# A change to a kernel

A Trainium2 kernel in Tile. Each change is traced through the code before it is run; then its result is given, and at the end why.

## The inputs

From the reference program:

~~~python
D_MODEL = 1024
BATCH = 1
SEQ = 256
DEPTH = 1
CHUNK = 64
N_META = 16
BLOCK = math.gcd(N_META, CHUNK)
N_MIXERS = 2
N_LAYERS_A = (DEPTH + N_MIXERS - 1) // N_MIXERS
N_LAYERS_B = DEPTH // N_MIXERS
EPS = 1e-6
D_FF = 2816
A_HEADS = 8
A_DK = D_MODEL // 2 // A_HEADS
A_DV = D_MODEL // A_HEADS
A_CONV = 4
A_QK = A_HEADS * A_DK
A_V = A_HEADS * A_DV
A_COLS = 2 * A_QK + 2 * A_V + 2 * A_HEADS
B_HEADS = 8
B_DK = 128
B_DV = D_MODEL // B_HEADS
B_F = B_HEADS * B_DK
B_I = B_HEADS * B_DV
B_COLS = 2 * B_F + 2 * B_I
DEPTH_2 = 2
N_A_LAYERS = DEPTH_2 // 2
N_B_LAYERS = DEPTH_2 - N_A_LAYERS
NEG_INF = -1e30
GDN_QK_HEADS = 8
GDN_V_HEADS = 16
GDN_HEAD_DIM = 128
GDN_QK_DIM = GDN_QK_HEADS * GDN_HEAD_DIM
GDN_V_DIM = GDN_V_HEADS * GDN_HEAD_DIM
GDN_CONV_DIM = 2 * GDN_QK_DIM + GDN_V_DIM
GDN_IN_DIM = GDN_CONV_DIM + GDN_V_DIM + 2 * GDN_V_HEADS
GDN_CONV_WIDTH = 4
GDN_CHUNK = 64
SWA_Q_HEADS = 16
SWA_KV_HEADS = 4
SWA_GROUP = SWA_Q_HEADS // SWA_KV_HEADS
SWA_WINDOW = 128
def setup_inputs(seed=0):
    out = dict(first_inputs(seed))
    for name, value in second_inputs(seed + 1).items():
        if name != "x":
            out[name + "_2"] = value
    return out
def setup_inputs(seed=0):
    import zlib
    import numpy as np
    out = dict(_drawn_inputs(seed))
    spreads = {}
    factors = {'a_conv_b': 3.451,
     'a_norm_w_2': 4.205,
     'a_out_norm_w_2': 6.774,
     'kv_norm_w_2': 8.0,
     'b_norm_w_2': 8.0,
     'b_sinks_2': 197.091,
     'ffn_norm_w_2': 4.184,
     'ffn_conv_b_2': 4.063,
     'final_norm_w_2': 22.533,
     'rel_bias_table_2': 3.201}
    for name, (base, spread) in spreads.items():
        noise = np.random.default_rng([zlib.crc32(name.encode()), seed]).standard_normal(out[name].shape)
        drawn = base * np.exp(spread * noise) if base else spread * noise
        out[name] = jnp.asarray(drawn.astype(out[name].dtype))
    for name, factor in factors.items():
        out[name] = (out[name] * factor).astype(out[name].dtype)
    return out
~~~

## The kernel

This version passes the check below. Parts that the changes do not touch are left out, as marked.

~~~python
import math
from contextlib import ExitStack, contextmanager
import numpy as np
import concourse.bass as bass
import concourse.tile as tile
from concourse import mybir
from concourse._compat import with_exitstack
F32 = mybir.dt.float32
F32R = mybir.dt.float32r
I32 = mybir.dt.int32
AF = mybir.ActivationFunctionType
ALU = mybir.AluOpType
AX = mybir.AxisListType
PSUM = bass.MemoryType.PSUM
DRAM = bass.MemoryType.DRAM
D = 1024
KD = 8
NM = 16
SEQ = 256
TT = NM + SEQ
KF = 22
EPS = 1e-6
NEG = -1e30
G_COL = 0
AC_W = 96
AC_B = AC_W + 32
GC_W = AC_B + 8
FC_W = GC_W + 128
FC_B = FC_W + 2 * 132
# ... lines 30 to 36 stand in the diff
K_TRI = 128
K_ML = 256
NKC = 512
class Weave:
    def __init__(self, pe, dve):
        self.pe, self.fill_dve = pe, dve
        self.now = self.dve = self.block = self.pool = 0.0
        self.done, self.fillers, self.chains, self.active, self.delayed = set(), [], [], [], []
        self.free = [0.0] * 8
    def mark(self, *name):
        self.done.add(name)
    def work(self, d, after=0.0):
        self.dve = max(self.dve, self.now + after) + d
        return self.dve
    def later(self, gen, t):
        self.delayed.append([t, gen])
    def gate(self, depth):
        while self.now < self.free[-depth]:
            yield self.free[-depth]
    def step(self):
        while self.fillers:
            try:
                r = next(self.fillers[0])
            except StopIteration:
                self.fillers.pop(0)
                return True
            self.block = 1e9
            if r is None:
                self.now += self.pe
                self.work(self.fill_dve)
                return True
            if isinstance(r, float):
                self.block = r
            return False
        self.block = 1e9
        return False
    def advance(self, c, pool):
        try:
            cost, lat, d = next(c[1])
            self.now += cost
            c[0] = (self.work(d) if d else self.now) + lat
        except StopIteration:
            pool.remove(c)
    def need(self, name):
        while name not in self.done:
            ready = [c for c in self.delayed if c[0] <= self.now]
            if ready:
                self.advance(ready[0], self.delayed)
            elif not self.step():
                self.now = min([c[0] for c in self.delayed] + [self.block])
    def run(self, conc):
        while self.chains or self.active or self.delayed or self.fillers:
            for c in list(self.chains):
                if len(self.active) < conc and all(d in self.done for d in c[0]):
                    self.active.append([self.now, c[1]])
                    self.chains.remove(c)
            pick = None
            for pool in (self.delayed, self.active):
                for c in pool:
                    if pick is None and c[0] <= self.now:
                        pick = (c, pool)
            if pick is not None:
                self.advance(*pick)
            elif not self.step():
                self.now = min([c[0] for c in self.delayed + self.active] + [self.block])
@with_exitstack
def stack_kernel(ctx, tc, w, xt, cols, rows, gw, baw, rel, kc, kb, out):
    nc = tc.nc
    V, S, P_, T_ = nc.vector, nc.scalar, nc.gpsimd, nc.tensor
    const = ctx.enter_context(tc.tile_pool(name="const", bufs=1))
    wraw = ctx.enter_context(tc.tile_pool(name="wraw", bufs=4))
    wspl = ctx.enter_context(tc.tile_pool(name="wspl", bufs=5))
# ... lines 109 to 120 left out
    def after(first, then):
        tc.add_manual_dep(then.ins, first.ins.name,
                          mybir.DependencyInfo(mybir.DependencyClass.NoSync, mybir.DependencyReason.DATA),
                          reason="order")
    lastw, lastmm = [None], [None]
# ... lines 126 to 130 left out
    def load_half(u, raw=None):
        if raw is None:
            raw = whole.get(u)
            if raw is None:
                raw = wraw.tile([128, 1024], F32, name="raw", tag="raw")
            lastw[0] = nc.sync.dma_start(out=raw, in_=w[u // 2, :, (u % 2) * 1024:(u % 2) * 1024 + 1024])
# ... lines 137 to 140 left out
        hi = pool.tile([128, 1024], F32R, name="whi", tag="whi")
        lo = pool.tile([128, 1024], F32R, name="wlo", tag="wlo")
        for c in ((0, 512), (512, 1024)):
            S.copy(hi[:, c[0]:c[1]], raw[:, c[0]:c[1]])
# ... lines 145 to 149 left out
    def more_weights(first, tiles):
        with tc.tile_pool(name="wx", bufs=3) as pool:
            state["extra"], state["end"] = pool, (first + tiles) // 8
            yield
# ... lines 154 to 163 left out
    def wtile(base, i):
        t = base + i
        hf = t // 8
        u = hf
# ... lines 168 to 171 left out
        ahead(hf, u)
        hi, lo, _ = state["half"][hf]
# ... lines 174 to 182 left out
    raw0 = wraw.tile([128, 1024], F32, name="raw", tag="raw")
# ... lines 184 to 189 left out
        raws.append(wraw.tile([128, 1024], F32, name="raw", tag="raw"))
# ... lines 191 to 202 left out
    S.activation(out=dm0, in_=epsc[:, 0:1], func=AF.Silu)
# ... lines 204 to 245 left out
        V.tensor_scalar(out=t.bitcast(I32), in0=v.bitcast(I32), scalar1=1, scalar2=None,
                        op0=ALU.logical_shift_right)
        V.tensor_scalar(out=y.bitcast(I32), in0=t.bitcast(I32), scalar1=-1, scalar2=0x5f3759df,
                        op0=ALU.mult, op1=ALU.add)
# ... lines 250 to 255 left out
    def warm(ps, n, dep=None):
        for _ in range(n):
            ins = T_.matmul(ps[:, 0:128], ones, ones, start=True, stop=True)
            if dep is not None:
                after(dep, ins)
    class Norm:
# ... lines 262 to 266 left out
        def add(self, src, warm=True):
            a = self.acc[:, :self.T]
            if self.pe is not None:
                sq = wk.tile([128, TT], F32, name="sq", tag="sq", bufs=3)
                S.activation(out=sq[:, :self.T], in_=src, func=AF.Square)
# ... lines 272 to 275 left out
            elif self.n == 0:
                S.activation(out=a, in_=src, func=AF.Square)
            else:
                sq = wk.tile([128, TT], F32, name="sq", tag="sq", bufs=3)
                S.activation(out=sq[:, :self.T], in_=src, func=AF.Square)
# ... lines 281 to 288 left out
        def finish(self, half=False, act=True, fill=(0, 0)):
# ... lines 290 to 296 left out
            if pa is None:
                pa = ps_ax()
                for src in (self.acc, self.last):
                    for i, o in enumerate(offs):
                        ins = T_.matmul(pa[:, i:i + 1], src[:, o:o + 128], ones[:, 0:1],
                                        start=src is self.acc and i == 0, stop=src is self.last and i == n - 1)
                if fill[0]:
                    warm(pw, fill[0], ins)
# ... lines 305 to 314 left out
            for i, o in enumerate(offs):
                wd = NM if (T == TT and i == 0) else 128
                ins = T_.transpose(pb[:, o:o + wd], rt[:wd, i:i + 1].to_broadcast([wd, 128]), ident[:wd, :wd])
            if fill[1]:
                warm(pw, fill[1], ins)
            rb = wk.tile([128, TT], F32, name="rb", tag="rb", bufs=2)
            S.copy(rb[:, :T], pb[:, :T])
# ... lines 322 to 325 left out
        S.activation(out=xh[:, k, t0:], in_=hk, func=AF.Identity, scale=gcol(gi, k))
        V.scalar_tensor_tensor(out=xl[:, k, t0:], in0=hk, scalar=gcol(gi, k),
                               in1=xh[:, k, t0:].bitcast(F32), op0=ALU.mult, op1=ALU.subtract)
    def prep_full(k, gi, t0, rb):
# ... lines 330 to 332 left out
        V.scalar_tensor_tensor(out=xn[:, :T], in0=hk, scalar=gcol(gi, k), in1=rb[:, :T],
                               op0=ALU.mult, op1=ALU.mult)
        S.copy(xh[:, k, t0:], xn[:, :T])
        V.tensor_tensor(out=xl[:, k, t0:], in0=xn[:, :T], in1=xh[:, k, t0:].bitcast(F32), op=ALU.subtract)
# ... lines 337 to 341 left out
    def split(dh, dl, src):
        S.copy(dh, src)
        V.tensor_tensor(out=dl, in0=src, in1=dh.bitcast(F32), op=ALU.subtract)
    def down(base, kt, rhs, T, t0, post, fin, group=0, pss=None):
# ... lines 346 to 353 left out
        with tc.tile_pool(name="yg", bufs=1) as yp:
# ... lines 355 to 365 left out
    def ffn(base, T, t0, rb, conv, post, fin, group=4, gi=None):
        with tc.tile_pool(name="hid", bufs=1) as hp, more_weights(base, 66 * KD):
# ... lines 368 to 411 left out
    nc.gpsimd.dma_start(out=rowt, in_=bass.AP(tensor=rows.tensor, offset=rows.offset, ap=[[0, 128], [1, 64]]))
# ... lines 413 to 425 left out
    def lnsig(x, n, pool, dep=None):
        a = pool.tile([128, n], F32, name="lg_a")
        V.scalar_tensor_tensor(out=a, in0=x, scalar=-1.0, in1=x, op0=ALU.mult, op1=ALU.max)
        e = pool.tile([128, n], F32, name="lg_e")
        ins = S.activation(out=e, in_=a, func=AF.Exp, scale=-1.0)
        if dep is not None:
            after(dep, ins)
        V.tensor_scalar(out=a, in0=e, scalar1=2.0, scalar2=None, op0=ALU.add)
        V.reciprocal(a, a)
        y = pool.tile([128, n], F32, name="lg_y")
        V.tensor_tensor(out=y, in0=e, in1=a, op=ALU.mult)
        V.tensor_tensor(out=a, in0=y, in1=y, op=ALU.mult)
        V.tensor_scalar(out=e, in0=a, scalar1=1.0 / 17.0, scalar2=None, op0=ALU.mult)
        for d in (15, 13, 11, 9, 7, 5, 3):
            V.scalar_tensor_tensor(out=e, in0=e, scalar=1.0 / d, in1=a, op0=ALU.add, op1=ALU.mult)
        V.scalar_tensor_tensor(out=e, in0=e, scalar=1.0, in1=y, op0=ALU.add, op1=ALU.mult)
# ... lines 442 to 448 left out
    with tc.tile_pool(name="ml", bufs=1) as mp, tc.tile_pool(name="mw", bufs=2) as mq, more_weights(base, 32 * KD):
# ... lines 450 to 453 left out
        P_.memset(va[:, 0, :, 0:128], 0.0)
        P_.memset(va[:, :, :, 128:130], 1.0)
        wmt = [mp.tile([128, 256], F32, name=f"wm{i}") for i in range(4)]
        for t in wmt:
            P_.memset(t, 0.0)
# ... lines 459 to 474 left out
        def ev_v(m, ps):
# ... lines 476 to 481 left out
            S.copy(va[:, 1:3, m, 0:128], pt[:, 0:256].rearrange("p (a b) -> p a b", a=2))
            S.copy(va[:16, 0, m, 0:128], pt[:16, 256:384])
# ... lines 484 to 496 left out
        V.tensor_tensor(out=gr, in0=psg[:16, :TT], in1=rb[:16, :], op=ALU.mult)
# ... lines 498 to 502 left out
        V.tensor_tensor(out=g_sb, in0=pgt[:, 0:48].rearrange("p (a b) -> p a b", a=3),
                        in1=rowt[:, 0:16].unsqueeze(1).to_broadcast([128, 3, 16]), op=ALU.add)
# ... lines 505 to 509 left out
        V.tensor_scalar(out=fx, in0=fx, scalar1=0.0, scalar2=None, op0=ALU.min)
        V.scalar_tensor_tensor(out=lff, in0=lg, scalar=-2.0, in1=fx, op0=ALU.mult, op1=ALU.add)
# ... lines 512 to 523 left out
        V.scalar_tensor_tensor(out=G_[:16, 0, :], in0=psf[:16, 0:8], scalar=-1.0, in1=g_sb[:16, 0, 0:8],
                               op0=ALU.mult, op1=ALU.add)
        V.scalar_tensor_tensor(out=G_[:, 1:3, :], in0=psf[:, 8:24].rearrange("p (a b) -> p a b", a=2), scalar=-1.0,
                               in1=g_sb[:, 1:3, 0:8], op0=ALU.mult, op1=ALU.add)
# ... lines 528 to 536 left out
        V.tensor_tensor_scan(out=mt, data0=gt, data1=gt, initial=0.0, op0=ALU.max, op1=ALU.max)
# ... lines 538 to 545 left out
        def exp_after(ins):
            after(lastsilu[0], ins)
        def sc(hp):
# ... lines 549 to 551 left out
            for hd, pa in zip(hds, pas):
                for i in range(2):
                    T_.transpose(pa[:, i * 128:i * 128 + 128], M_[:, i, hd:hd + 1].to_broadcast([128, 128]), ident)
# ... lines 555 to 567 left out
                exp_after(S.activation(out=wx, in_=wx, func=AF.Exp, scale=-1.0))
                wm = wmt[hd % 4]
                exp_after(S.activation(out=wm[:16], in_=pa[:16, 0:256], func=AF.Exp, scale=-1.0, bias=G_[:16, 0, hd:hd + 1]))
                V.scalar_tensor_tensor(out=wm[:16], in0=pa[:16, 256:512], scalar=0.125, in1=wm[:16], op0=ALU.mult,
                                       op1=ALU.mult)
                V.scalar_tensor_tensor(out=wx, in0=pq[:, 0:384], scalar=0.125, in1=wx, op0=ALU.mult, op1=ALU.mult)
                wms[hd], wxs[hd] = wm, wx
        def num(hd):
            wm, wx = wms.pop(hd), wxs.pop(hd)
            pn = ps_mm()
            T_.matmul(pn[:, 0:130], wm[:, 0:128], va[:, 0, hd, :], start=True, stop=False)
            T_.matmul(pn[:, 0:130], wx[:, 0:128], va[:, 1, hd, :], start=False, stop=True)
            T_.matmul(pn[:, 256:386], wm[:, 128:256], va[:, 0, hd, :], start=True, stop=False)
            T_.matmul(pn[:, 256:386], wx[:, 128:256], va[:, 1, hd, :], start=False, stop=False)
            T_.matmul(pn[:, 256:386], wx[:, 256:384], va[:, 2, hd, :], start=False, stop=True)
            pnv = pn.rearrange("p (a b) -> p a b", a=2)
            dn = sm.tile([128, 2], F32, name="dn", tag="dn")
            V.tensor_copy(dn, pnv[:, :, 128])
            V.scalar_tensor_tensor(out=dn, in0=dn, scalar=-1.0, in1=dn, op0=ALU.mult, op1=ALU.max)
            V.scalar_tensor_tensor(out=dn, in0=dn, scalar=2.0, in1=em[:, :, hd], op0=ALU.mult, op1=ALU.max)
            V.reciprocal(dn, dn)
            hb = mq.tile([128, 2, 128], F32, name="hb", tag="hb")
            for i in range(2):
                S.activation(out=hb[:, i, :], in_=pnv[:, i, 0:128], func=AF.Copy, scale=dn[:, i:i + 1])
            pns[hd] = hb
        def fin_head(hd):
            hb = pns.pop(hd)
            pt = ps_ax()
            for i in range(2):
                T_.transpose(pt[:, i * 128:i * 128 + 128], hb[:, i, :], ident)
            y = mq.tile([128, 256], F32, name="my", tag="my")
            V.scalar_tensor_tensor(out=y, in0=ogs.pop(hd), scalar=1.0, in1=pt[:, 0:256], op0=ALU.add, op1=ALU.mult)
            split(hh[:, hd, :], hl[:, hd, :], y)
        def ogp(m):
            ps = proj_m(base, ogpos[m], KD, xrhs(NM), SEQ)
            t = wk.tile([128, TT], F32, name="ot", tag="fu0", bufs=3)
            V.tensor_tensor(out=t[:, :SEQ], in0=ps, in1=rb[:, NM:], op=ALU.mult)
            og = mq.tile([128, SEQ], F32, name="og", tag="og", bufs=6)
            S.activation(out=og, in_=t[:, :SEQ], func=AF.Tanh, scale=0.5)
            ogs[m] = og
        for i in range(4):
            kqp(4 + i)
            ogp(i)
        em = mp.tile([128, 2, 8], F32, name="em")
        V.tensor_tensor(out=em, in0=F_, in1=M_, op=ALU.add)
        exp_after(S.activation(out=em, in_=em, func=AF.Exp, scale=-1.0))
        V.tensor_scalar(out=em, in0=em, scalar1=2.0, scalar2=None, op0=ALU.mult)
        sc(0)
        for i in range(8):
            num(i)
            if i % 2 == 0:
                ogp(4 + i // 2)
                if i < 6:
                    sc(i // 2 + 1)
            if i:
                fin_head(i - 1)
        fin_head(7)
        base += 24 * KD
        down(base, 8, lambda k: (hh[:, k, :], hl[:, k, :]), SEQ, NM, (3, False), fin, group=4)
        base += 8 * KD
    _, rb = n2.finish()
# ... lines 629 to 635 stand in the diff
    gx_ = gvp.tile([128, 4096], F32, name="gx", tag="Vn")
    xg = gx_[:, 0:2048].rearrange("p (k t) -> p k t", k=KD)
    u0 = base // 8 + 66
    whole.update({u0: gx_[:, 2048:3072], u0 + 1: gx_[:, 3072:4096], u0 + 2: None, u0 + 3: None})
    def fin(m):
        S.activation(out=xg[:, m, :], in_=h[:, m, NM:], func=AF.Identity, scale=gcol(6, m))
        if m == 0:
            n3.append(Norm(SEQ, True))
        n3[0].add(h[:, m, NM:])
    ffn(base, SEQ, NM, rb, None, (5, True), fin)
    base += 66 * KD
    _, rb = n3[0].finish()
    n4 = Norm(SEQ)
    with tc.tile_pool(name="gd", bufs=1) as gp, tc.tile_pool(name="gw", bufs=2) as gq:
        def unit():
            return gp.tile([128, SEQ], F32, name="u1k", tag="u1k", bufs=55)
        def unit_r():
            return gp.tile([128, SEQ], F32R, name="u1k", tag="u1k", bufs=55)
        Vn = gvp.tile([128, 2, 16, 128], F32, name="Vn", tag="Vn")
        bat = unit()
        nc.gpsimd.dma_start(out=bat, in_=baw.rearrange("p a b -> p (a b)"))
        pss = ps_mm("mm")
        qT, kT = {}, {}
        def conv4(c, ps, scaled=True):
            if not scaled:
                zr = wk.tile([128, TT], F32, name="zr", tag="sq", bufs=3)[:, :SEQ]
                V.tensor_tensor(out=zr, in0=ps, in1=rb[:, :SEQ], op=ALU.mult)
                ps = zr
            wc = lambda tap: colt[:, GC_W + tap * 32 + c:GC_W + tap * 32 + c + 1]
            y = wk.tile([128, TT], F32, name="gy", tag="fu0", bufs=3)[:, :SEQ]
            S.activation(out=y, in_=ps, func=AF.Copy, scale=wc(3))
            for d in (1, 2, 3):
                V.scalar_tensor_tensor(out=y[:, d:], in0=ps[:, :SEQ - d], scalar=wc(3 - d), in1=y[:, d:],
                                       op0=ALU.mult, op1=ALU.add)
            return y
        pos = {km: i for i, km in enumerate(GD_ORDER)}
        fill = Weave(pe=0.32, dve=0.14)
        nfill = [0]
        def ps_fill(late):
            if not late:
                return ps_mm()
            nfill[0] += 1
            return ps_mm("st") if nfill[0] % 3 else ps_ax()
        tanh0 = [None]
        def tanh_silu(dst, y):
            t = wk.tile([128, TT], F32, name="vs", tag="fu1", bufs=2)[:, :SEQ]
            tanh0[0] = S.activation(out=t, in_=y, func=AF.Tanh, scale=0.5)
            V.scalar_tensor_tensor(out=dst, in0=t, scalar=1.0, in1=y, op0=ALU.add, op1=ALU.mult)
        def ev_qk(m, ps):
            y = conv4((m + 8) % 16, ps, m >= 4)
            dst = unit()
            (kT if m < 8 else qT)[m % 8] = dst
            tanh_silu(dst, y)
            t = fill.work(1.2 if m >= 4 else 1.55)
            fill.free.append(t)
            fill.later(sumsq(m, dst), fill.work(0.34, t + 0.6 - fill.now) + 0.3)
        def sumsq(m, src):
            sq = wk.tile([128, TT], F32, name="sq", tag="sq", bufs=3)
            S.activation(out=sq[:, :SEQ], in_=src, func=AF.Square)
            yield 0.0, 1.0, 0.0
            for i in range(2):
                T_.matmul(pss[:, i * 16 + m:i * 16 + m + 1], sq[:, i * 128:i * 128 + 128], ones[:, 0:1],
                          start=True, stop=True)
            fill.mark("q", m)
            yield 0.43, 0.0, 0.0
        def qkp(m):
            late = ("g",) in fill.done
            yield from fill.gate(3)
            ps = ps_fill(late)[:, :SEQ]
            b0 = base + pos["kq"[m // 8], m % 8] * KD
            for k in range(KD):
                mm3(ps, wtile(b0, k), xrhs(NM)(k), k == 0, k == KD - 1)
                yield
            ev_qk(m, ps)
        def vp(m):
            late = ("g",) in fill.done
            yield from fill.gate(3)
            ps = ps_fill(late)[:, :SEQ]
            b0 = base + pos["v", m] * KD
            for k in range(KD):
                mm3(ps, wtile(b0, k), xrhs(NM)(k), k == 0, k == KD - 1)
                yield
# ... lines 718 to 721 left out
            fill.later(vt(m, y), fill.work(0.34, t + 0.6 - fill.now) + 0.3)
        def vt(m, y):
            while ("n",) not in fill.done:
                yield 0.0, 0.5, 0.0
# ... lines 726 to 731 left out
            fill.mark("v", m)
            yield 0.43, 0.0, 0.0
        bar = gp.tile([32, SEQ], F32, name="bar")
        bab = gp.tile([128, 2, 32], F32, name="bab")
# ... lines 736 to 748 left out
        def gates():
            yield 0.0, 0.8, 0.0
# ... lines 751 to 754 left out
            yield 0.2, 0.3, 0.2
            fill.mark("b")
        ssk = gp.tile([128, 2, 8], F32, name="ssk")
        nq2 = gp.tile([128, 2, 8], F32, name="nq2")
        nk = gp.tile([128, 2, 8], F32, name="nk")
        nkh = gp.tile([128, 2, 8], F32, name="nkh")
        rk2 = gp.tile([128, 2, 8], F32, name="rk2")
        ax_ = gp.tile([128, 2, 16], F32, name="ax_")
        ea = gp.tile([128, 16], F32, name="ea")
        gg = gp.tile([128, 2, 16], F32, name="gg")
        bt = gp.tile([128, 2, 16], F32, name="bt")
        cc = gp.tile([128, 2, 16], F32, name="cc")
        cn = gp.tile([128, 2, 16], F32, name="cn")
        gc = gp.tile([128, 2, 16], F32, name="gc")
        gx = gp.tile([128, 16], F32, name="gx")
        def norms():
# ... lines 771 to 773 left out
            rk = rsqrt_dve(sskf, 16, gp)
# ... lines 775 to 777 left out
            fill.mark("n")
            yield 0.0, 0.0, 2.4
        def norms_q():
# ... lines 781 to 783 left out
            yield 0.0, 0.0, 0.1
            fill.mark("nq")
        def gates2():
            V.tensor_tensor(out=ax_, in0=bab[:, :, 16:32],
                            in1=rowt[:, 16:32].unsqueeze(1).to_broadcast([128, 2, 16]), op=ALU.add)
            axf = ax_.rearrange("p a b -> p (a b)")
            lg = lnsig(axf, 32, gp)
            V.tensor_scalar(out=axf, in0=axf, scalar1=0.0, scalar2=None, op0=ALU.max)
            V.scalar_tensor_tensor(out=axf, in0=lg, scalar=2.0, in1=axf, op0=ALU.mult, op1=ALU.add)
            after(tanh0[0], S.activation(out=ea, in_=rowt[:, 32:48], func=AF.Exp))
            V.scalar_tensor_tensor(out=gg, in0=ax_, scalar=-1.0, in1=ea.unsqueeze(1).to_broadcast([128, 2, 16]),
# ... lines 795 to 799 left out
            for i in range(2):
                V.tensor_tensor(out=cc[:, i, :].rearrange("p (a b) -> p a b", b=2),
                                in0=bt[:, i, :].rearrange("p (a b) -> p a b", b=2),
                                in1=rk2[:, i, :].unsqueeze(2).to_broadcast([128, 8, 2]), op=ALU.mult)
            V.tensor_scalar(out=cn, in0=cc, scalar1=-1.0, scalar2=None, op0=ALU.mult)
            yield 0.0, 1.5, 3.6
# ... lines 806 to 810 left out
            V.tensor_tensor(out=gx, in0=pgc[:, 32:48], in1=gc[:, 0, :], op=ALU.subtract)
            yield 0.3, 0.3, 0.2
            fill.mark("g")
        N21, A, zs, hhs, hls = {}, {}, {}, {}, {}
        def urows(g):
            t = ud[g // 16]
            return bass.AP(tensor=t.tensor, offset=t.offset + (g % 16) * UG, ap=[[128, 128], [UG, 2], [1, 128]])
        def zp(m):
            yield from fill.gate(3)
            ps = ps_fill(True)[:, :SEQ]
            b0 = base + pos["z", m] * KD
            for k in range(KD):
                mm3(ps, wtile(b0, k), xrhs(NM)(k), k == 0, k == KD - 1)
                yield
            t = wk.tile([128, TT], F32, name="zt", tag="fu1", bufs=2)[:, :SEQ]
            S.activation(out=t, in_=ps, func=AF.Tanh, scale=0.5)
            z = unit()
            V.scalar_tensor_tensor(out=z, in0=t, scalar=1.0, in1=ps, op0=ALU.add, op1=ALU.mult)
            zs[m] = z
            fill.free.append(fill.work(0.34, 0.7))
            fill.mark("z", m)
        def stage1(q8):
            kt, qt = kT.pop(q8), qT.pop(q8)
            pk = ps_mm("mm")
            T_.matmul(pk[:, 0:256], kt[:, 0:128], kt, start=True, stop=True)
            T_.matmul(pk[:, 256:384], kt[:, 128:256], kt[:, 128:256], start=True, stop=True)
            pq = ps_mm("mm")
            T_.matmul(pq[:, 0:256], kt[:, 0:128], qt, start=True, stop=True)
            T_.matmul(pq[:, 256:384], kt[:, 128:256], qt[:, 128:256], start=True, stop=True)
            pqm = gq.tile([128, 2, 128], F32, name="pqm", tag="pqm", bufs=1)
            V.tensor_tensor(out=pqm, in0=pq[:, 0:384].rearrange("p (a b) -> p a b", a=3)[:, 0:3:2, :],
                            in1=tri.unsqueeze(1).to_broadcast([128, 2, 128]), op=ALU.mult)
            U, A[q8], N21[q8] = [unit(), unit()], [unit(), unit(), unit()], unit()
            pgs = ps_mm("mm")
            for j in range(2):
                vh = 2 * q8 + j
                pg = pgs[:, j * 256:j * 256 + 256]
                for i in range(2):
                    T_.transpose(pg[:, i * 128:i * 128 + 128], gc[:, i, vh:vh + 1].to_broadcast([128, 128]), ident)
                dc = gq.tile([128, 384], F32, name="dc", tag="dc", bufs=2)
                for i in range(2):
                    S.activation(out=dc[:, i * 256:i * 256 + 128], in_=pg[:, i * 128:i * 128 + 128], func=AF.Relu,
                                 scale=-1.0, bias=gc[:, i, vh:vh + 1])
                S.activation(out=dc[:, 128:256], in_=pg[:, 128:256], func=AF.Exp, bias=gx[:, vh:vh + 1])
                dv = dc.rearrange("p (a b) -> p a b", a=3)[:, 0:3:2, :]
                S.activation(out=dv, in_=dv, func=AF.Exp, scale=-1.0)
                for i in range(2):
                    V.scalar_tensor_tensor(out=U[j][:, i * 128:i * 128 + 128], in0=pk[:, i * 256:i * 256 + 128],
                                           scalar=cn[:, i, vh:vh + 1], in1=dc[:, i * 256:i * 256 + 128],
                                           op0=ALU.mult, op1=ALU.mult)
                t = fill.work(0.8)
                fill.later(ustore(q8, j, U[j]), t + 0.5)
                V.tensor_tensor(out=N21[q8][:, j * 128:j * 128 + 128], in0=pk[:, 128:256], in1=dc[:, 128:256],
                                op=ALU.mult)
                V.tensor_tensor(out=A[q8][2][:, j * 128:j * 128 + 128], in0=pq[:, 128:256], in1=dc[:, 128:256],
                                op=ALU.mult)
                V.tensor_tensor(out=A[q8][j].rearrange("p (a b) -> p a b", a=2), in0=pqm, in1=dv, op=ALU.mult)
                fill.work(1.1)
                yield 0.86, 0.3, 0.0
        stored = [0]
        def ustore(q8, j, u):
# ... lines 872 to 878 stand in the diff
                while ("q", 8 + q8) not in fill.done:
# ... lines 880 to 914 stand in the diff
            u = [unit(), unit()]
            for j in range(2):
                nc.sync.dma_start(out=u[j], in_=urows(4 * q8 + 2 * j))
# ... lines 918 to 939 stand in the diff
            r32 = unit()[:, 0:128].rearrange("p (g n) -> p g n", g=4)
            pr = ps_mm("mm")
            for b in (0, 64):
                for g in range(4):
                    ins = T_.matmul(pr[b + 32:b + 64, g * 32:g * 32 + 32], us(g, b, 32, b + 32, 32), X[b:b + 32, g, b:b + 32],
                                    start=True, stop=True)
# ... lines 946 to 952 stand in the diff
                for g in range(4):
                    T_.matmul(px[b:b + 32, g * 32:g * 32 + 32], r32[b + 32:b + 64, g, :],
                              Y[b + 32:b + 64, g, b + 32:b + 64], start=True, stop=True)
                for g in range(4 if b == 0 else 0):
                    T_.matmul(px[b + 32:b + 64, g * 32:g * 32 + 32], Y[b + 32:b + 64, g, b + 32:b + 64],
                              r32[b + 32:b + 64, g, :], start=True, stop=True)
# ... lines 959 to 971 stand in the diff
                T_.matmul(px[0:64, g * 64:g * 64 + 64], r64[64:128, g, :], Y[64:128, g, 64:128], start=True, stop=True)
            V.tensor_copy(Y[0:64, :, 64:128], px[0:64, 0:256].rearrange("p (g n) -> p g n", g=4))
            yield 0.43, 0.4, 0.3
            yield from solve(q8, Y)
        def solve(q8, Y):
            n21 = N21.pop(q8)
            pcs = [unit(), unit()]
            pc = [pcs[g // 2][:, (g % 2) * 128:(g % 2) * 128 + 128] for g in range(4)]
            fill.need(("v", 2 * q8))
            fill.need(("v", 2 * q8 + 1))
            pw = ps_mm("mm")
            for j in range(2):
                vh = 2 * q8 + j
                T_.matmul(pw[:, j * 128:j * 128 + 128], Y[:, 2 * j], Vn[:, 0, vh, :], start=True, stop=True)
                S.activation(out=pc[2 * j], in_=pw[:, j * 128:j * 128 + 128], func=AF.Copy,
                             scale=cc[:, 0, vh:vh + 1])
            yield 0.43, 1.0, 0.0
            pw2 = ps_mm("mm")
            for j in range(2):
                T_.matmul(pw2[:, j * 128:j * 128 + 128], n21[:, j * 128:j * 128 + 128], pc[2 * j],
                          start=True, stop=True)
            V.tensor_tensor(out=Vn[:, 1, 2 * q8:2 * q8 + 2, :], in0=Vn[:, 1, 2 * q8:2 * q8 + 2, :],
                            in1=pw2[:, 0:256].rearrange("p (a b) -> p a b", a=2), op=ALU.subtract)
            yield 0.43, 0.4, 0.34
            pw3 = ps_mm("mm")
            for j in range(2):
                vh = 2 * q8 + j
                T_.matmul(pw3[:, j * 128:j * 128 + 128], Y[:, 2 * j + 1], Vn[:, 1, vh, :], start=True, stop=True)
                S.activation(out=pc[2 * j + 1], in_=pw3[:, j * 128:j * 128 + 128], func=AF.Copy,
                             scale=cc[:, 1, vh:vh + 1])
            yield 0.43, 1.0, 0.0
            yield from outp(q8, pc)
        def outp(q8, pc):
            aa = A.pop(q8)
            po = ps_mm("mm")
            ss = sm.tile([128, 4], F32, name="ss", tag="ss")
            for j in range(2):
                o0 = j * 256
                T_.matmul(po[:, o0:o0 + 128], aa[j][:, 0:128], pc[2 * j], start=True, stop=True)
                T_.matmul(po[:, o0 + 128:o0 + 256], aa[2][:, j * 128:j * 128 + 128], pc[2 * j], start=True, stop=False)
                T_.matmul(po[:, o0 + 128:o0 + 256], aa[j][:, 128:256], pc[2 * j + 1],
                          start=False, stop=True)
            obs = [unit(), unit()]
            ob = [obs[g // 2][:, (g % 2) * 128:(g % 2) * 128 + 128] for g in range(4)]
            for g in range(4):
                S.activation(out=ob[g], in_=po[:, g * 128:g * 128 + 128], func=AF.Square,
                             accum_out=ss[:, g:g + 1])
            rv = sm.tile([128, 4], F32, name="rv", tag="rv")
            V.scalar_tensor_tensor(out=rv.rearrange("p (j i) -> p j i", j=2),
                                   in0=ss.rearrange("p (j i) -> p j i", j=2), scalar=4.0 / 128.0,
                                   in1=nq2[:, :, q8].unsqueeze(1).to_broadcast([128, 2, 2]),
                                   op0=ALU.mult, op1=ALU.add)
            ro = rsqrt_dve(rv, 4, sm)
            for g in range(4):
                S.activation(out=ob[g], in_=po[:, g * 128:g * 128 + 128], func=AF.Copy, scale=ro[:, g:g + 1])
            yield 1.28, 2.7, 1.2
            pt = ps_mm("mm")
            for g in range(4):
                T_.transpose(pt[:, g * 128:g * 128 + 128], ob[g], ident)
            for j in range(2):
                vh = 2 * q8 + j
                fill.need(("z", vh))
                y = gq.tile([128, 256], F32, name="gyo", tag="gyo", bufs=1)
                V.scalar_tensor_tensor(out=y, in0=pt[:, j * 256:j * 256 + 256], scalar=colt[:, WO_C:WO_C + 1],
                                       in1=zs.pop(vh), op0=ALU.mult, op1=ALU.mult)
                hhs[vh], hls[vh] = unit_r(), unit_r()
                split(hhs[vh], hls[vh], y)
            yield 0.85, 0.8, 1.5
            fill.mark("h", q8)
        base_o = base + 48 * KD
        def op_all():
            while any(("v", m) not in fill.done for m in range(16)):
                yield ("v",)
            acc = [ps_mm("st"), ps_mm("st"), ps_ax(), ps_ax()]
            pss = [acc[j // 2][:, (j % 2) * SEQ:(j % 2) * SEQ + SEQ] for j in range(KD)]
            for k in range(16):
                while ("h", k // 2) not in fill.done:
                    yield ("h", k // 2)
                for j in range(KD):
                    mm3(pss[j], wtile(base_o, KD * k + j), (hhs[k], hls[k]), k == 0 and j % 2 == 0, k == 15 and j % 2 == 1)
                    yield
            for j in range(KD):
                ev_o(j, pss[j])
        def ev_o(m, ps):
            V.tensor_tensor(out=h[:, m, NM:], in0=ps, in1=h[:, m, NM:], op=ALU.add)
            prep(m, 9, NM)
            n4.add(h[:, m, NM:])
        first()
        gen = {"k": qkp, "q": lambda m: qkp(8 + m), "v": vp, "z": zp}
        fill.fillers = [gen[kind](m) for kind, m in GD_ORDER[4:]] + [op_all()]
        fill.chains = [([("q", 4)], gates()), ([("q", m) for m in range(8)], norms()),
                       ([("q", m) for m in range(8, 16)], norms_q()), ([("n",), ("b",)], gates2()),
                       ([("g",)], front(0)), ([("s", 0)], invert(0)), ([("f", 0)], front(1)),
# ... lines 1065 to 1071 stand in the diff
        base += 64 * KD
    gv.close()
    _, rb = n4.finish()
    n5 = Norm(SEQ)
    def fin(m):
        prep(m, 7, NM)
        n5.add(h[:, m, NM:])
    bctx = ctx.enter_context(ExitStack())
    bp = bctx.enter_context(tc.tile_pool(name="bias", bufs=1))
    relt = bp.tile([32, 16], F32, name="relt")
    kbt = bp.tile([33, 384], F32, name="kbt")
    msk = bp.tile([16, 384], F32, name="msk")
    bv = bp.tile([16, 384], F32, name="bv")
    Tb = bp.tile([128, 16, 256], F32, name="Tb")
    bvd = gdr.tile([16, 16, 384], F32, name="bvd")
    def bias_in():
        nc.gpsimd.dma_start(out=relt, in_=rel)
        nc.gpsimd.dma_start(out=kbt, in_=kb)
        nc.gpsimd.dma_start(out=msk, in_=bass.AP(tensor=kb.tensor, offset=kb.offset + 32 * 384, ap=[[0, 16], [1, 384]]))
    def bias_rows():
        pb = ps_ax()
        T_.matmul(pb[:16, 0:384], relt, kbt[:32, :], start=True, stop=True)
        V.tensor_tensor(out=bv, in0=pb[:16, 0:384], in1=msk, op=ALU.add)
        nc.gpsimd.dma_start(out=bvd.rearrange("q h x -> h q x"), in_=bv.unsqueeze(1).to_broadcast([16, 16, 384]))
    pace = bp.tile([128, 16], F32, name="pace")
    def bias_tile(a):
        P_.tensor_copy(pace[:, a:a + 1], newest[0].bitcast(F32))
        nc.gpsimd.dma_start(out=Tb[8 * a:8 * a + 8], in_=bass.AP(
            tensor=bvd.tensor, offset=bvd.offset + (a % 2) * 8 * (16 * 384 - 1) + 127 - 16 * (a // 2), ap=[[16 * 384 - 1, 8], [384, 16], [1, 256]]))
    background[:] = [bias_in, lambda: None, bias_rows, lambda: None]
    for a in range(16):
        background += [lambda a=a: bias_tile(a)]
    ffn(base, SEQ, NM, rb, 0, None, fin, gi=9)
    base += 66 * KD
    rt, rb = n5.finish()
    n6 = Norm(SEQ)
    def fin(m):
        prep(m, 10, NM)
        n6.add(h[:, m, NM:])
    with more_weights(base, 20 * KD), tc.tile_pool(name="at", bufs=1) as ap_, tc.tile_pool(name="aw", bufs=2) as aq:
        kk = ap_.tile([128, 2, SEQ], F32, name="kk")
        vt = ap_.tile([128, 2, 256], F32, name="vt")
        hh = ap_.tile([128, 8, SEQ], F32R, name="ahh")
        hl = ap_.tile([128, 8, SEQ], F32R, name="ahl")
        def ev_kv(m, ps):
            if m < 2:
                V.tensor_tensor(out=kk[:, m, :], in0=ps, in1=rb[:, :SEQ], op=ALU.mult)
            else:
                t = wk.tile([128, TT], F32, name="vtt", tag="fu0", bufs=3)[:, :SEQ]
                S.copy(t, ps)
                pt = ps_ax()
                for i in range(2):
                    T_.transpose(pt[:, i * 128:i * 128 + 128], t[:, i * 128:i * 128 + 128], ident)
                for i in range(2):
                    S.activation(out=vt[:, i, (m - 2) * 128:(m - 2) * 128 + 128], in_=pt[:, i * 128:i * 128 + 128],
                                 func=AF.Copy, scale=rt[:, i:i + 1])
        proj(base, 4, KD, xrhs(NM), SEQ, ev_kv, group=4)
        base += 4 * KD
        for k in range(KD):
            prep(k, 8, NM)
        qts, pts = {}, {}
# ... lines 1133 to 1137 left out
        def hq_of(m, hf):
            return (m if m < 4 else m + 4) + 4 * hf
        def sco(m):
# ... lines 1141 to 1144 left out
            for c0, c1, i, n in ((0, 128, 0, 128), (128, 384, 1, 256)):
                for hf in range(2):
                    pr = slice(64 * hf, 64 * hf + 64)
                    T_.matmul(pq[hf][:, c0:c1], qt[pr, 128 * i:128 * i + 128], kk[pr, (h0 + 4 * hf) // 8, 0:n],
                              start=True, stop=True)
            for hf in range(2):
                hq, ps_ = h0 + 4 * hf, pq[hf]
# ... lines 1152 to 1156 left out
                V.reduce_max(out=mx[:, hf, 0:1], in_=s[:, 0:128], axis=AX.X)
                V.reduce_max(out=mx[:, hf, 1:2], in_=s[:, 128:384], axis=AX.X)
# ... lines 1159 to 1162 left out
            for hf in range(2):
                hq = h0 + 4 * hf
                sk = rowt[:, 48 + hq:49 + hq]
                s = ss[hf]
                V.tensor_scalar(out=nm[:, hf, :], in0=mx[:, hf, :], scalar1=sk, scalar2=-1.0,
                                op0=ALU.max, op1=ALU.mult)
                S.activation(out=s[:, 0:128], in_=s[:, 0:128], func=AF.Exp, bias=nm[:, hf, 0:1],
                             accum_out=dn[:, hf, 0:1])
                S.activation(out=s[:, 128:384], in_=s[:, 128:384], func=AF.Exp, bias=nm[:, hf, 1:2],
                             accum_out=dn[:, hf, 1:2])
                S.activation(out=es[:, hf, :], in_=nm[:, hf, :], func=AF.Exp, bias=sk)
# ... lines 1174 to 1176 left out
        def pv(m):
            ss, dn = pts.pop(m)
            pTs = []
            for hf in range(2):
                pt = ps_ax()
                for i in range(3):
                    T_.transpose(pt[:, i * 128:i * 128 + 128], ss[hf][:, i * 128:i * 128 + 128], ident)
                pT = aq.tile([128, 384], F32, name="pT", tag="pT", bufs=3)
                S.copy(pT, pt[:, 0:384])
                pTs.append(pT)
            po = ps_mm("mm" if m >= 6 else None)
            for hf in range(2):
                kv = hq_of(m, hf) // 4
                v0 = vt[:, 0, kv * 64:kv * 64 + 64]
                v1 = vt[:, 1, kv * 64:kv * 64 + 64]
                pT = pTs[hf]
                o0 = hf * 64
# ... lines 1194 to 1196 left out
            on = aq.tile([128, 256], F32, name="on", tag="on", bufs=2)
            V.tensor_tensor(out=on.rearrange("p (n f d) -> p n f d", n=2, f=2),
                            in0=po[:, 0:256].rearrange("p (n f d) -> p n f d", n=2, f=2),
                            in1=dn.rearrange("p f n -> p n f").unsqueeze(3).to_broadcast([128, 2, 2, 64]),
                            op=ALU.mult)
            px = ps_ax()
            for i in range(2):
                T_.transpose(px[:, i * 128:i * 128 + 128], on[:, i * 128:i * 128 + 128], ident)
            S.copy(hh[:, m, :], px[:, 0:256])
            V.tensor_tensor(out=hl[:, m, :], in0=px[:, 0:256], in1=hh[:, m, :].bitcast(F32), op=ALU.subtract)
# ... lines 1207 to 1227 left out
    with tc.tile_pool(name="fo", bufs=1) as fp:
# ... lines 1229 to 1232 left out
        for k in (0, 1, 2, 3, 6, 7):
            V.scalar_tensor_tensor(out=o[k // 2][:, k % 2, :], in0=h[:, k, NM:], scalar=gcol(11, k), in1=n7.pb[:, :SEQ],
                                   op0=ALU.mult, op1=ALU.mult)
            if k < 2:
                P_.tensor_tensor(out=o[2][:, k, :], in0=o[2][:, k, :], in1=rb[:, :SEQ], op=ALU.mult)
# ... lines 1238 to 1320 left out
~~~

## The check

Each version is built for the chip and then run in the instruction-level simulator with its race detector on. The run must end, and the outputs must be finite and agree with the reference within bounds. A version can fail by a data race, a semaphore race, a deadlock, NaN or inf, wrong values, a read of memory that it has not written, or a refusal by the build. The simulator fills memory that was never written with NaN and refuses most reads of bytes that still belong to an earlier tile. Tile gives a tile its slot at its first write; tiles of one tag take their slots in the order in which the code first writes them, while other ready work may be reordered; a deadlock over slots is found when the kernel is built.

## Change 1, to the kernel above

~~~diff
--- before.py
+++ after.py
@@ -30,7 +30,7 @@
 WO_C = FC_B + 88
 NCOL = WO_C + 1
 LOOK = 3
-INVERT_COST = 55.0
+INVERT_COST = 51.0
 GD_ORDER = [(kind, m) for kind, a, b in (("k", 0, 8), ("q", 0, 4), ("z", 0, 8), ("q", 4, 8), ("z", 8, 16), ("v", 0, 16))
             for m in range(a, b)]
 K_ID = 0
@@ -629,7 +629,7 @@
     gdr = ctx.enter_context(tc.tile_pool(name="gdr", bufs=1, space=DRAM))
     UG = 4 * 129 * 32
     ud = [gdr.tile([16, UG], F32, name=f"ud{i}") for i in range(2)]
-    xyd = [gdr.tile([64, 32, 64], F32, name=f"xyd{i}") for i in range(2)]
+    xyd = [gdr.tile([2, 64, 2, 512], F32, name=f"xyd{i}") for i in range(2)]
     n3 = []
     gv = ctx.enter_context(ExitStack())
     gvp = gv.enter_context(tc.tile_pool(name="gv", bufs=1))
@@ -872,7 +872,11 @@
             (nc.gpsimd if q8 < 4 else nc.scalar).dma_start(out=urows(4 * q8 + 2 * j), in_=u)
             stored[0] += 1
             if stored[0] % 8 == 0:
-                fill.mark("s", stored[0] // 8 - 1)
+                hf = stored[0] // 8 - 1
+                yield 0.0, 4.0, 0.0
+                bload(2 * hf)
+                bload(2 * hf + 1)
+                fill.mark("s", hf)
             yield 0.0, 0.0, 0.0
         def front(hf):
             for q8 in range(4 * hf, 4 * hf + 4):
@@ -880,35 +884,42 @@
                     yield 0.0, 0.5, 0.0
                 yield from stage1(q8)
             fill.mark("f", hf)
-        B = gp.tile([128, 32, 32], F32, name="B", tag="B")
-        Z = gp.tile([128, 32, 32, 2], F32, name="Z", tag="Z")
-        P_.memset(Z, 0.0)
-        P_.memset(Z.rearrange("p a b t -> p (a b t)")[:, 0:2048:66], 1.0)
-        tmp = gp.tile([128, 256], F32, name="tmp")
+        Bs = [gp.tile([128, 32, 32], F32, name=f"B{i}", tag=f"B{i}") for i in range(2)]
+        Zs = [gp.tile([128, 1024], F32, name=f"Z{i}", tag=f"Z{i}") for i in range(2)]
+        for z in Zs:
+            P_.memset(z, 0.0)
+            for par in range(2):
+                P_.memset(z[64 * par:64 * par + 64, 16 * par:512:33], 1.0)
+        tmp = gp.tile([128, 144], F32, name="tmp")
         lastinv = [None]
-        xyt = [gp.tile([128, 4, 256], F32, name=f"XY{i}") for i in range(3)]
+        xyt = [gp.tile([128, 2, 4, 128], F32, name=f"XY{i}") for i in range(2)]
         for t in xyt:
             P_.memset(t, 0.0)
+        def bload(q):
+            for par in range(2):
+                p0 = 64 * par + 32 * (q % 2)
+                (nc.gpsimd if q < 2 and par == 0 else nc.scalar).dma_start(out=Bs[q // 2][p0:p0 + 32], in_=bass.AP(
+                    tensor=ud[q // 2].tensor, offset=ud[q // 2].offset + 32 * (q % 2) * 129 * 32,
+                    ap=[[129 * 32, 32], [128, 32], [1, 32]]))
         def invert(hf):
-            p0 = 64 * hf
-            pr = slice(p0, p0 + 64)
-            X, Y = Z[pr, :, :, 0], Z[pr, :, :, 1]
-            nc.gpsimd.dma_start(out=B[pr], in_=bass.AP(tensor=ud[hf].tensor, offset=ud[hf].offset,
-                                                     ap=[[129 * 32, 64], [128, 32], [1, 32]]))
+            B, z = Bs[hf], Zs[hf]
+            X = z[:, 0:512].rearrange("p (i c) -> p i c", c=16)
+            Y = z[:, 512:1024].rearrange("p (c i) -> p c i", c=16)
             first = None
             for i in range(31):
-                n = 31 - i
-                t = tmp[pr, 0:n * (i + 1)].rearrange("p (r j) -> p r j", r=n)
-                ins = P_.tensor_tensor(out=t, in0=X[:, i, 0:i + 1].unsqueeze(1).to_broadcast([64, n, i + 1]),
-                                 in1=B[pr, i, i + 1:32].unsqueeze(2).to_broadcast([64, n, i + 1]), op=ALU.mult)
+                n, w = 31 - i, i // 2 + 1
+                t = tmp[:, 0:n * w].rearrange("p (r j) -> p r j", r=n)
+                ins = P_.tensor_tensor(out=t, in0=X[:, i, 0:w].unsqueeze(1).to_broadcast([128, n, w]),
+                                 in1=B[:, i, i + 1:32].unsqueeze(2).to_broadcast([128, n, w]), op=ALU.mult)
                 if first is None and lastinv[0] is not None:
                     after(lastinv[0], ins)
                 first = ins
-                P_.tensor_tensor(out=X[:, i + 1:32, 0:i + 1], in0=X[:, i + 1:32, 0:i + 1], in1=t, op=ALU.add)
-            lastinv[0] = P_.tensor_copy(Y, X.rearrange("p i j -> p j i"))
-            nc.gpsimd.dma_start(out=xyd[hf], in_=Z[pr].rearrange("p a b t -> p a (b t)"))
-            fill.pool = max(fill.pool, fill.now + 6.0) + INVERT_COST
-            yield 0.0, fill.pool + 6.0 - fill.now, 0.0
+                P_.tensor_tensor(out=X[:, i + 1:32, 0:w], in0=X[:, i + 1:32, 0:w], in1=t, op=ALU.add)
+            lastinv[0] = P_.tensor_copy(Y, X.rearrange("p i c -> p c i"))
+            for par in range(2):
+                nc.gpsimd.dma_start(out=xyd[hf][par], in_=z[64 * par:64 * par + 64].rearrange("p (t e) -> p t e", t=2))
+            fill.pool = max(fill.pool, fill.now + 8.0) + INVERT_COST
+            yield 0.0, fill.pool + (15.0, 9.0)[hf] - fill.now, 0.0
             fill.mark("i", hf)
         turn = [0.0]
         def levels(q8):
@@ -918,22 +929,26 @@
             t = max(fill.now, turn[0])
             turn[0] = t + 5.0
             yield 0.0, t - fill.now, 0.0
-            if q8 < 6:
-                XY = xyt[q8 % 3]
-            elif q8 == 6:
-                XY = gp.tile([128, 4, 256], F32, name="XY", tag="B")
-                P_.memset(XY, 0.0)
+            if q8 in (0, 1, 6, 7):
+                XY = xyt[q8 % 2]
             else:
-                XY = gp.tile([128, 2048], F32, name="XY", tag="Z")[:, 0:1024].rearrange("p (g c) -> p g c", g=4)
-                P_.memset(XY, 0.0)
+                XY = gp.tile([128, 2, 4, 128], F32, name="XY", tag=("B0", "Z0", "B1", "Z1")[q8 - 2])
+                (V if q8 < 4 else P_).memset(XY, 0.0)
             src = xyd[q8 // 4]
+            def part(par, a, t, ap):
+                return bass.AP(tensor=src.tensor, offset=src.offset + (par * 64 + 16 * (q8 % 4) + a) * 1024 + t * 512, ap=ap)
             for a in range(4):
-                ins = nc.sync.dma_start(out=XY[32 * a:32 * a + 32, :, 64 * a:64 * a + 64], in_=bass.AP(
-                    tensor=src.tensor, offset=src.offset + (16 * (q8 % 4) + a) * 2048,
-                    ap=[[64, 32], [4 * 2048, 4], [1, 64]]))
-                after(lastw[0], ins)
-            xyv = XY.rearrange("p g (c t) -> p g c t", t=2)
-            X, Y = xyv[:, :, :, 0], xyv[:, :, :, 1]
+                r0 = 32 * a
+                for par in range(2):
+                    c0 = r0 + 16 * par
+                    if a < 3:
+                        ins = nc.sync.dma_start(out=XY[r0:r0 + 32, 0, :, c0:c0 + 16],
+                                                in_=part(par, a, 0, [[16, 32], [4 * 1024, 4], [1, 16]]))
+                        after(lastw[0], ins)
+                    ins = nc.sync.dma_start(out=XY[r0 + par:r0 + 32:2, 1, :, r0:r0 + 32],
+                                            in_=part(par, a, 1, [[32, 16], [4 * 1024, 4], [1, 32]]))
+                    after(lastw[0], ins)
+            X, Y = XY[:, 0], XY[:, 1]
             yield 0.0, 3.0, 0.0
             def us(g, r0, nr, c0, ncl):
                 return u[g // 2][r0:r0 + nr, (g % 2) * 128 + c0:(g % 2) * 128 + c0 + ncl]
@@ -946,7 +961,8 @@
                     if b == 0 and g == 0:
                         after(lastmm[0], ins)
             for b in (32, 96):
-                S.copy(r32[b:b + 32], pr[b:b + 32, 0:128].rearrange("p (g n) -> p g n", g=4))
+                S.copy(r32[b:b + 32].rearrange("p g (c t) -> p g c t", t=2),
+                       pr[b:b + 32, 0:128].rearrange("p (g t c) -> p g c t", g=4, t=2))
             yield 0.5, 0.9, 0.0
             px = ps_mm("mm")
             for b in (0, 64):
@@ -959,13 +975,15 @@
             for b in (0, 64):
                 V.tensor_copy(Y[b:b + 32, :, b + 32:b + 64], px[b:b + 32, 0:128].rearrange("p (g n) -> p g n", g=4))
                 if b == 0:
-                    V.tensor_copy(X[32:64, :, 0:32], px[32:64, 0:128].rearrange("p (g n) -> p g n", g=4))
+                    V.tensor_copy(X[32:64, :, 0:32].rearrange("p g (t c) -> p g c t", t=2),
+                                  px[32:64, 0:128].rearrange("p (g c t) -> p g c t", g=4, t=2))
             yield 1.0, 0.4, 0.8
             r64 = unit().rearrange("p (g n) -> p g n", g=4)
             pr = ps_mm("mm")
             for g in range(4):
                 T_.matmul(pr[64:128, g * 64:g * 64 + 64], us(g, 0, 64, 64, 64), X[0:64, g, 0:64], start=True, stop=True)
-            S.copy(r64[64:128], pr[64:128, 0:256].rearrange("p (g n) -> p g n", g=4))
+            S.copy(r64[64:128].rearrange("p g (b c t) -> p (g b) c t", b=2, t=2),
+                   pr[64:128, 0:256].rearrange("p (g b t c) -> p (g b) c t", g=4, b=2, t=2))
             yield 0.43, 0.7, 0.0
             px = ps_mm("mm")
             for g in range(4):
@@ -1065,7 +1083,7 @@
                        ([("s", 1), ("s", 0)], invert(1))]
         for q8 in range(8):
             cond = [("i", q8 // 4)]
-            if 3 <= q8 < 6:
+            if q8 >= 6:
                 cond.append(("h", q8 - 3))
             fill.chains.append((cond, levels(q8)))
         fill.run(6)
~~~

### Trace

**Step 1. Hunks in order.**
- `INVERT_COST` goes 55.0 to 51.0. It feeds only the emission-time model in `Weave`.
- `xyd` goes from `[64, 32, 64]` to `[2, 64, 2, 512]` per half (DRAM).
- `ustore`: at every eighth store it yields 4.0, calls `bload` twice, then marks `("s", hf)`.
- `B`, `Z` become `Bs`, `Zs` (tags B0, B1, Z0, Z1). `tmp` is 144 wide. There are two `xyt`, not three.
- `invert` works on 128 partitions, 64 per column parity. The new helper is `bload`.
- `levels` takes `xyt[q8 % 2]` for q8 0, 1, 6, 7 and tags B0, Z0, B1, Z1 for 2 to 5. Its loads are new.
- The `r32`, `X[32:64]` and `r64` copies permute columns.
- The `levels` chains: `3 <= q8 < 6` becomes `q8 >= 6`.

**Step 2. `bload` indices.** UG = 4·129·32 = 16512, and diagonal block a of matrix g starts at (4g+a)·4128. q = 0 reads blocks 0 to 31 into partitions 0..31 and 64..95. q = 1 reads 32 to 63 into 32..63 and 96..127. The last element is 63·4128 + 31·128 + 31 = 264063, below 16·16512 = 264192. All eight stores of the half are emitted first, because `bload` is called only when `stored[0] % 8 == 0`, after the eighth store. Both parity halves of B are therefore written from stored bytes.

**Step 3. The inversion.** `z[64*par.., 16*par:512:33]` hits index 16·par + 33k, which is row 2k+par, column k. The last index is 495 or 511, so all 16 ones fit. Column c thus stands for true column 2c+par.
- Trip i=0: w=1, n=31.
- Trip i=14: n·w = 17·8 = 136, the largest, inside the 144 of `tmp`.
- Trip i=30: w=16, n=1.

With par=1 and i even, the last of the w columns still holds zero in row i, so the extra product is harmless. `Y` is X transposed, in elements 512 to 1023.

**Step 4. Readback.** The store puts parity, block, t, e at `(par*64+blk)*1024 + t*512 + e`. `part` uses blk = 16·(q8%4)+a, with step 4·1024 per g. This agrees. X lands with columns split (t c) and natural rows. Y rows land on partitions r0+par+2c with natural columns. The step of two partitions is in dim 0 of a DMA; the rule cited in the Trainium skill's DMA page is about later dims.

X for a=3 is not loaded. The readers are `X[b:b+32, g, b:b+32]` with b = 0, 64 and `X[0:64, g, 0:64]`, so block 3 is never read.

**Step 5. Permuted copies.** `pr` has columns (g t c); `r32` takes them as (c t), hence natural. `px` from `r32` is natural, and goes back to `X[32:64, :, 0:32]` as (t c), matching the X columns there. `r64` does the same per 32-block b. Each view has at most three free dims (8, 16, 2 for `r64`). Values close.

**Step 6. Reuse of XY.** Does q8=6 read stale blocks of q8=0? `Y[b:b+32, :, b+32:b+64]`, `X[32:64, :, 0:32]` and `Y[0:64, :, 64:128]` are rewritten before their reads. The other off-diagonal blocks stay zero. Tags B0 and Z0 are reused only after `("i", 0)`, B1 and Z1 only after `("i", 1)`, so their earlier readers are already emitted. Chain 3 starts 15 time units behind chain 0, so `("h", 3)` does not come before chain 0's reads are emitted.

Space: 4+8+1+12 = 25 KiB before; 8+8+0.56+8 KiB after. It shrinks.

**Step 7. The condition on the chains.** Formerly `levels(3)` waited for `("h", 0)`. Now it needs only `("i", 0)`. What limited resource do `levels` chains take at their start? `u = [unit(), unit()]` followed by `nc.sync.dma_start(out=u[j], ...)`, emitted before the `turn` yield. `unit` has `bufs=55` under tag `u1k`. Do four starts fit?

Units still needed when `("i", 0)` is marked:
- `A[q8]`: three units for each of eight q8 after both fronts, 24, read last in `outp`.
- `N21[q8]`: 8, read in `solve`.
- `zs`: 16, read in `outp`.

The total is 48, provided front(1) and all z are emitted by then.

**Step 8. Is that so at the mark?** `invert` yields until at least 8 + 51 + 15 = 74 after the inversion is emitted, itself 4 or more after the eighth store. The fillers after the k projections, up to the last z, are q0-3, z0-7, q4-7, z8-15: 24 projections of eight steps at 0.32, about 61 in all, plus about 14 for sixteen stage1 yields at 0.86. Several of them run before the eighth store, since `front(0)` itself needs q0-3. `front(1)` needs q4-7, which come sixteen projections after k, about 41. It follows with eight yields of about 2, so about 70 after k. The mark is roughly 110 after k. The `gate(3)` waits could stretch this, but the margin is large. All 48 are therefore expected to be live.

**Step 9. The starts by hand.** At the mark, `active` holds `invert(1)`, and conc is 6, so `levels` 0, 1, 2, 3 all enter (five active).
- levels(0): u takes live units 49 and 50; its first yield is zero, it emits the XY loads, then waits 3.0.
- levels(1): 51, 52, waits 5.
- levels(2): 53, 54, waits 10.
- levels(3): 55, and its second u needs a 56th slot.
- Only at about 3.0 does levels(0) first write `r32 = unit()`, a 57th.

Before the change levels(3) was absent: 54, then `r32` is exactly 55, which fits. That matches the constant of the passing kernel.

**Step 10. Can a slot come free?** Each of the 55 has a last reader. `u` of chain 0 is released by the `us(g, 0, 64, 64, 64)` matmuls into `pr`. That chain comes after `r32`, since X[32:64] is computed from `r32`, and those matmuls read X[0:64].

The first write of `r32` follows u of chain 3 in code order, and first writes of a tag keep that order. `N21` is read in `solve`, A and z in `outp`, all behind `r32` of their own chain. u of chains 1 to 3 likewise need an `r32` of their own.

So the second u of chain 3 waits for a slot, every release waits for an `r32`, and every `r32` waits behind that u. The cycle closes. Reordering other ready work does not help, because kT, qT, U and `bat` have no remaining reader and are already not counted.

**Step 11. Remaining places.** `bload` on `nc.scalar` waits on earlier stores, which adds no cycle. The memsets of XY on V and Pool write SBUF only.

**Step 12. Weighing.** The arithmetic of the new layout holds. The one fault is the widened start condition, with 56 live units of tag `u1k` against 55 slots, met when the kernel is built. What remains uncertain is the emission timing of the z projections and the omitted lines. The forecast is a deadlock over slots.

Verdict before the run: it deadlocks (chance of passing: 24 in 100).

### Result

The version deadlocked.

~~~text
DeadlockException: Deadlock detected!
Tile u1k_9101 (needed by I-9103, InstDMACopy from kernel.py::928) is waiting for a slot of tag 'u1k' (without tag= or offset=, a tile's tag is its name) of pool 'gd' (bufs=55); all of that tag's slots are held by u1k_7411, u1k_7457, u1k_7497, u1k_7520, u1k_7521, u1k_7522, u1k_7523, u1k_7565, u1k_7566, u1k_7567, u1k_7568, u1k_7611, u1k_7612, u1k_7613, u1k_7614, u1k_7657, u1k_7658, u1k_7659, u1k_7660, u1k_7692, u1k_7729, u1k_7767, u1k_7805, u1k_7910, u1k_8031, u1k_8032, u1k_8033, u1k_8034, u1k_8107, u1k_8108, u1k_8109, u1k_8110, u1k_8208, u1k_8209, u1k_8210, u1k_8211, u1k_8243, u1k_8279, u1k_832 [cut]
Tile whi_9954 (needed by I-9956, InstTensorCopy from kernel.py::144) is waiting for a slot of tag 'whi' (without tag= or offset=, a tile's tag is its name) of pool 'wspl' (bufs=5); all of that tag's slots are held by whi_9299, whi_9464, whi_9728, whi_9798, whi_9894.
Tile raw_10457 (needed by I-10458, InstDMACopy from kernel.py::136) is waiting for a slot of tag 'raw' (without tag= or offset=, a tile's tag is its name) of pool 'wraw' (bufs=4); all of that tag's slots are held by raw_10026, raw_10209, raw_10329, raw_9952.
If the tiles on a line above must be live at the same time, raise bufs= for their tag or give some of them another tag.
  line 1333, in kernel: with tile.TileContext(nc) as tc:
~~~

## Trying a fix

Steps 9 and 10 found it: u1k_9101, needed by I-9103 at line 928, is the `u` load for which all 55 slots of `u1k` are held; the printed holder list is cut. `if q8 >= 6:` admits `levels(3)` too early. The repair must make q8 3 to 5 wait again.

~~~diff
--- before.py
+++ after.py
@@ -1084,5 +1084,5 @@
         for q8 in range(8):
             cond = [("i", q8 // 4)]
-            if q8 >= 6:
+            if q8 >= 3:
                 cond.append(("h", q8 - 3))
             fill.chains.append((cond, levels(q8)))
~~~

At most three `levels` chains are now open. With 48 longer-lived units, six `u` tiles and the first `r32` make 55, so `r32` can be written and releases follow. The waits of q8 6 and 7 stay, and no space is added. Later overlap of `r64`, `pcs` and `obs` could still differ with the moved emission times, and the deadlock may have hidden a layout fault; both look less likely than a pass. Chance of passing: 82 in 100.

The patched version passed the check.

The run confirms that restoring the waits of q8 3 to 5 cures the fault for the check; it was not made on a chip. It does not show that each wait is needed. "The repair must make q8 3 to 5 wait again" is too strong: taking `u` after the turn yield may be another place to mend. The patch may order more than needed, and it gives up the wider overlap of the `levels` chains that `q8 >= 6` allowed.

## Why change 1 failed

The deciding rule is in the check text: tiles of one tag are first written in code order. A later tile, `r32`, therefore cannot pass a `u` that still waits, although writing it is what would lead to a release.

In the passing kernel `3 <= q8 < 6` protected these lines. The pair of chain 3 was taken only after `("h", 0)`, when chain 0 had already given back its own.

On a chip. The build stops while the instructions are being ordered, so no program exists and nothing reaches a chip.

The trace in hindsight. One figure in step 8 is false: `stage1` yields `0.86, 0.3, 0.0`, about 1.2 in the model and not "about 2". The "about 70 after k" is too high as well, since even eight yields of 2 after 41 give 57. Both only bring the end of `front(1)` earlier and leave the count as it was. Steps 9 and 10 decided the case, and they hold.

Step 8 also rested on a timing estimate ("roughly 110 after k") and on omitted lines. The result settles its doubt as to whether the tag is full; the holder list, being cut, does not confirm each of the 48. Steps 2 to 6 on layout are consistent with the patched version, which keeps those lines and passes.

To carry over. When a change drops or loosens a start condition of chains that take slots of a shared tag, count the live tiles with every newly admissible chain started. Check that some release does not itself need a later tile of that tag.
